# Accumulator-release semaphore rebased: one increment at the start of the Vector program, and shifted thresholds on the Scalar and Tensor engines

A Trainium2 kernel in raw Bass, reviewed for correctness before it was run.

## The reference

~~~python
import math
import jax, jax.numpy as jnp
from jax import lax
import numpy as np
D_MODEL = 2048
BATCH = 1
SEQ = 256
DEPTH = 2
CHUNK = 64
Q_BLOCK = 128
ROPE_THETA = 10000.0
NORM_EPS = 1e-6
HEAD_NORM_EPS = 1e-5
NEG_INF = -1e30
N_EVEN = (DEPTH + 1) // 2
N_ODD = DEPTH // 2
A_WIDTH = D_MODEL // 2
A_HD = 64
A_HEADS = A_WIDTH // A_HD
A_KV = max(1, A_HEADS // 8)
A_GROUP = A_HEADS // A_KV
SWA_WINDOW = 128
SWA_CHUNKS = SWA_WINDOW // CHUNK
B_WIDTH = D_MODEL - A_WIDTH
B_HD = 128
B_HEADS = B_WIDTH // (2 * B_HD)
C_HEADS = 4
C_DK = D_MODEL // 2 // C_HEADS
C_DV = D_MODEL // C_HEADS
C_RANK = 16
GATE_TAU = 16.0
AB_SIZES = (A_HEADS * A_HD, A_KV * A_HD, A_KV * A_HD, A_WIDTH,
            B_HEADS * 2 * B_HD, B_HEADS * 2 * B_HD, B_WIDTH, B_WIDTH)
AB_IN = sum(AB_SIZES)
AB_MIX = A_WIDTH + B_WIDTH
C_SIZES = (C_HEADS * C_DK, C_HEADS * C_DK, C_HEADS * C_DV, C_HEADS * C_DV, C_RANK)
C_IN = sum(C_SIZES)
C_MIX = C_HEADS * C_DV
kernel_name = "chunk_causal_hybrid_swa_diff_gla"
def _split(t, sizes):
    idx = [int(i) for i in np.cumsum(sizes)[:-1]]
    return jnp.split(t, idx, axis=-1)
def _rms(x, g, eps):
    xf = x.astype(jnp.float32)
    y = xf * lax.rsqrt(jnp.mean(xf * xf, axis=-1, keepdims=True) + eps)
    return (y * g.astype(jnp.float32)).astype(x.dtype)
def _rope(x, pos):
    d = x.shape[-1]
    half = d // 2
    inv = ROPE_THETA ** (-jnp.arange(half, dtype=jnp.float32) / half)
    ang = pos.astype(jnp.float32)[:, None] * inv[None, :]
    shape = (1, x.shape[1]) + (1,) * (x.ndim - 3) + (half,)
    cos = jnp.cos(ang).reshape(shape)
    sin = jnp.sin(ang).reshape(shape)
    x1 = x[..., :half].astype(jnp.float32)
    x2 = x[..., half:].astype(jnp.float32)
    return jnp.concatenate([x1 * cos - x2 * sin, x2 * cos + x1 * sin], axis=-1).astype(x.dtype)
def _band(t):
    n_c = t.shape[1]
    parts = []
    for j in range(SWA_CHUNKS - 1, -1, -1):
        pad = [(0, 0)] * t.ndim
        pad[1] = (j, 0)
        parts.append(jnp.pad(t, pad)[:, :n_c])
    return jnp.concatenate(parts, axis=2)
def sliding_window_sink_attention(q, k, v, sinks):
    bn, s_len, _, d = q.shape
    n_c = s_len // CHUNK
    qc = q.reshape(bn, n_c, CHUNK, A_KV, A_GROUP, d)
    kb = _band(k.reshape(bn, n_c, CHUNK, A_KV, d))
    vb = _band(v.reshape(bn, n_c, CHUNK, A_KV, d))
    s = jnp.einsum('bclkgd,bcmkd->bckglm', qc, kb).astype(jnp.float32) * (d ** -0.5)
    shifts = np.arange(SWA_CHUNKS - 1, -1, -1)
    valid = jnp.arange(n_c)[:, None] >= shifts[None, :]
    valid = jnp.repeat(valid, CHUNK, axis=1)
    s = jnp.where(valid[None, :, None, None, None, :], s, NEG_INF)
    sink = sinks.astype(jnp.float32).reshape(A_KV, A_GROUP)[None, None, :, :, None, None]
    sink = jnp.broadcast_to(sink, s.shape[:-1] + (1,))
    p = jax.nn.softmax(jnp.concatenate([s, sink], axis=-1), axis=-1)[..., :-1]
    o = jnp.einsum('bckglm,bcmkd->bclkgd', p.astype(v.dtype), vb)
    return o.reshape(bn, s_len, A_HEADS * d)
def differential_attention(q, k, v, lam, head_gain, lambda_init):
    bn, s_len, h, _, d = q.shape
    n_qb = s_len // Q_BLOCK
    k_chunk = jnp.arange(s_len) // CHUNK
    scale = d ** -0.5
    def block(args):
        qb, qi = args
        s = jnp.einsum('bqhcd,bkhcd->bhcqk', qb, k).astype(jnp.float32) * scale
        q_chunk = (qi * Q_BLOCK + jnp.arange(Q_BLOCK)) // CHUNK
        s = jnp.where(k_chunk[None, :] <= q_chunk[:, None], s, NEG_INF)
        p = jax.nn.softmax(s, axis=-1)
        w = p[:, :, 0] - lam * p[:, :, 1]
        return jnp.einsum('bhqk,bkhv->bqhv', w.astype(v.dtype), v)
    qs = jnp.swapaxes(q.reshape(bn, n_qb, Q_BLOCK, h, 2, d), 0, 1)
    o = lax.map(block, (qs, jnp.arange(n_qb)))
    o = jnp.swapaxes(o, 0, 1).reshape(bn, s_len, h, 2 * d)
    o = _rms(o, head_gain, HEAD_NORM_EPS) * (1.0 - lambda_init)
    return o.reshape(bn, s_len, h * 2 * d)
def hybrid_attention_layer(hn, w_in, w_out, sinks, lq1, lk1, lq2, lk2, head_gain, lambda_init, pos):
    bn, s_len, _ = hn.shape
    aq, ak, av, ag, bq, bk, bv, bg = _split(hn @ w_in, AB_SIZES)
    aq = _rope(aq.reshape(bn, s_len, A_HEADS, A_HD), pos)
    ak = _rope(ak.reshape(bn, s_len, A_KV, A_HD), pos)
    av = av.reshape(bn, s_len, A_KV, A_HD)
    a_out = sliding_window_sink_attention(aq, ak, av, sinks)
    bq = _rope(bq.reshape(bn, s_len, B_HEADS, 2, B_HD), pos)
    bk = _rope(bk.reshape(bn, s_len, B_HEADS, 2, B_HD), pos)
    bv = bv.reshape(bn, s_len, B_HEADS, 2 * B_HD)
    lam = (jnp.exp(jnp.sum(lq1.astype(jnp.float32) * lk1.astype(jnp.float32)))
           - jnp.exp(jnp.sum(lq2.astype(jnp.float32) * lk2.astype(jnp.float32)))
           + lambda_init)
    b_out = differential_attention(bq, bk, bv, lam, head_gain, lambda_init)
    y = jnp.concatenate([a_out * jax.nn.silu(ag), b_out * jax.nn.silu(bg)], axis=-1)
    return y @ w_out
def _gla_chunked(q, k, v, g):
    bn, s_len, h, dk = q.shape
    dv = v.shape[-1]
    n_c = s_len // CHUNK
    q = q.reshape(bn, n_c, CHUNK, h, dk)
    k = k.reshape(bn, n_c, CHUNK, h, dk)
    v = v.reshape(bn, n_c, CHUNK, h, dv)
    b = jnp.cumsum(g.reshape(bn, n_c, CHUNK, h, dk), axis=2)
    b_last = b[:, :, -1:]
    q_e = q * jnp.exp(b)
    k_e = k * jnp.exp(-b)
    k_t = k * jnp.exp(b_last - b)
    causal = jnp.tril(jnp.ones((CHUNK, CHUNK), dtype=bool))
    att = jnp.einsum('bclhd,bcmhd->bchlm', q_e, k_e)
    att = jnp.where(causal, att, 0.0)
    o_intra = jnp.einsum('bchlm,bcmhv->bclhv', att, v)
    decay = jnp.exp(b_last[:, :, 0])
    def step(state, inp):
        qe, kt, vc, dec = inp
        o = jnp.einsum('blhd,bhdv->blhv', qe, state)
        state = state * dec[..., None] + jnp.einsum('blhd,blhv->bhdv', kt, vc)
        return state, o
    s0 = jnp.zeros((bn, h, dk, dv), jnp.float32)
    xs = (jnp.moveaxis(q_e, 1, 0), jnp.moveaxis(k_t, 1, 0),
          jnp.moveaxis(v, 1, 0), jnp.moveaxis(decay, 1, 0))
    _, o_inter = lax.scan(step, s0, xs)
    o = o_intra + jnp.moveaxis(o_inter, 0, 1)
    return o.reshape(bn, s_len, h, dv)
def gla_layer(hn, w_in, w_gate2, gate_b, head_gain, w_out):
    bn, s_len, _ = hn.shape
    q, k, v, r, lr = _split(hn @ w_in, C_SIZES)
    z = lr @ w_gate2 + gate_b
    g = jax.nn.log_sigmoid(z.astype(jnp.float32)) / GATE_TAU
    q = q.reshape(bn, s_len, C_HEADS, C_DK).astype(jnp.float32) * (C_DK ** -0.5)
    k = k.reshape(bn, s_len, C_HEADS, C_DK).astype(jnp.float32)
    v = v.reshape(bn, s_len, C_HEADS, C_DV).astype(jnp.float32)
    g = g.reshape(bn, s_len, C_HEADS, C_DK)
    o = _gla_chunked(q, k, v, g).astype(hn.dtype)
    o = _rms(o, head_gain, HEAD_NORM_EPS).reshape(bn, s_len, C_MIX)
    return (o * jax.nn.silu(r)) @ w_out
def setup_inputs(seed: int = 0) -> dict:
    key = jax.random.key(seed)
    ks = jax.random.split(key, 17)
    f32 = jnp.float32
    nrm = lambda k, shape, s: jax.random.normal(k, shape, f32) * s
    return {
        "x": nrm(ks[0], (BATCH, SEQ, D_MODEL), 1.0),
        "norm_g": 1.0 + nrm(ks[1], (DEPTH, D_MODEL), 0.02),
        "final_g": 1.0 + nrm(ks[2], (D_MODEL,), 0.02),
        "ab_w_in": nrm(ks[3], (N_EVEN, D_MODEL, AB_IN), D_MODEL ** -0.5),
        "ab_w_out": nrm(ks[4], (N_EVEN, AB_MIX, D_MODEL), AB_MIX ** -0.5),
        "a_sinks": nrm(ks[5], (N_EVEN, A_HEADS), 0.5),
        "b_lq1": nrm(ks[6], (N_EVEN, B_HD), 0.1),
        "b_lk1": nrm(ks[7], (N_EVEN, B_HD), 0.1),
        "b_lq2": nrm(ks[8], (N_EVEN, B_HD), 0.1),
        "b_lk2": nrm(ks[9], (N_EVEN, B_HD), 0.1),
        "b_head_g": 1.0 + nrm(ks[10], (N_EVEN, 2 * B_HD), 0.02),
        "c_w_in": nrm(ks[11], (N_ODD, D_MODEL, C_IN), D_MODEL ** -0.5),
        "c_w_gate2": nrm(ks[12], (N_ODD, C_RANK, C_HEADS * C_DK), C_RANK ** -0.5),
        "c_gate_b": nrm(ks[13], (N_ODD, C_HEADS * C_DK), 0.1),
        "c_head_g": 1.0 + nrm(ks[14], (N_ODD, C_DV), 0.02),
        "c_w_out": nrm(ks[15], (N_ODD, C_MIX, D_MODEL), C_MIX ** -0.5),
    }
def reference(x, norm_g, final_g, ab_w_in, ab_w_out, a_sinks, b_lq1, b_lk1, b_lq2, b_lk2,
              b_head_g, c_w_in, c_w_gate2, c_gate_b, c_head_g, c_w_out):
    pos = jnp.arange(x.shape[1])
    h = x
    for l in range(DEPTH):
        hn = _rms(h, norm_g[l], NORM_EPS)
        i = l // 2
        if l % 2 == 0:
            lambda_init = 0.8 - 0.6 * math.exp(-0.3 * l)
            y = hybrid_attention_layer(hn, ab_w_in[i], ab_w_out[i], a_sinks[i],
                                       b_lq1[i], b_lk1[i], b_lq2[i], b_lk2[i],
                                       b_head_g[i], lambda_init, pos)
        else:
            y = gla_layer(hn, c_w_in[i], c_w_gate2[i], c_gate_b[i], c_head_g[i], c_w_out[i])
        h = h + y
    return _rms(h, final_g, NORM_EPS)
_drawn_inputs = setup_inputs
def setup_inputs(seed=0):
    import zlib
    import numpy as np
    out = dict(_drawn_inputs(seed))
    spreads = {}
    factors = {'final_g': 2.769, 'a_sinks': 8.0, 'b_lk2': 3.085, 'b_head_g': 6.511, 'c_head_g': 6.122}
    for name, (base, spread) in spreads.items():
        noise = np.random.default_rng([zlib.crc32(name.encode()), seed]).standard_normal(out[name].shape)
        drawn = base * np.exp(spread * noise) if base else spread * noise
        out[name] = __import__('jax').numpy.asarray(drawn.astype(out[name].dtype))
    for name, factor in factors.items():
        out[name] = (out[name] * factor).astype(out[name].dtype)
    return out
~~~

## The kernel before

This version passed the check below.

Parts that the change does not touch are left out, as marked.

~~~python
import math
from contextlib import ExitStack
import numpy as np
import concourse.bass as bass
from concourse import mybir
F32 = mybir.dt.float32
F32R = mybir.dt.float32r
U32 = mybir.dt.uint32
ALU = mybir.AluOpType
ACT = mybir.ActivationFunctionType
AX_X = mybir.AxisListType.X
P = 128
D = 2048
S = 256
NT = S // P
KT = D // P
CHUNK = 64
A_HD, A_HEADS, A_KV = 64, 16, 2
A_GROUP = A_HEADS // A_KV
B_HD, B_HEADS = 128, 4
B_MAPS = 2 * B_HEADS
C_HEADS, C_DK, C_DV, C_RANK = 4, 256, 512, 16
C_DKS = C_HEADS * C_DK
GATE_TAU = 16.0
THETA = 10000.0
NEG = -1e30
NORM_EPS, HEAD_EPS = 1e-6, 1e-5
LAMBDA_INIT = 0.8 - 0.6 * math.exp(-0.3 * 0)
N = 512
HALVES = 8
UNITS = 4
SPLIT_RING = 4
AQ, AK = 0, A_HEADS * A_HD
AG = AK + 2 * A_KV * A_HD
BQ = AG + D // 2
BK, BV, BG = BQ + 1024, BQ + 2048, BQ + 3072
CQ, CK, CV, CR = 0, C_DKS, 2 * C_DKS, 2 * C_DKS + C_HEADS * C_DV
CLR = CR + C_HEADS * C_DV
BLOCKS = [("kv", 0, "ab_in", AK, 2 * A_KV * A_HD)]
BLOCKS += [(k, c, "ab_in", at + N * c, N) for k, at in (("aq", AQ), ("bq", BQ), ("bk", BK), ("bv", BV), ("ag", AG), ("bg", BG)) for c in range(2)]
BLOCKS += [("out0", c, "ab_out", N * c, N) for c in range(4)]
BLOCKS += [("v", c, "c_in", CV + N * c, N) for c in range(4)]
BLOCKS += [(k, c, "c_in", at + N * c, N) for k, at in (("q", CQ), ("k", CK)) for c in range(2)]
BLOCKS += [("r", c, "c_in", CR + N * c, N) for c in range(4)]
BLOCKS += [("out1", c, "c_out", N * c, N) for c in range(4)]
NB = len(BLOCKS)
POS = {(k, c): p for p, (k, c, _, _, _) in enumerate(BLOCKS, 1)}
_widths = [("ident", P), ("cosA", NT * 32), ("sinA", NT * 32), ("cosB", NT * 64), ("sinB", NT * 64),
           ("mask", 5 * CHUNK), ("tri", P), ("cum64", P), ("rev64", P), ("rev128", CHUNK), ("tail", P)]
CONST_AT, CONST_W = {}, 0
# ... lines 51 to 77 left out
TASKS = []
# ... lines 79 to 132 left out
TASK = {name: k for k, (name, _) in enumerate(TASKS)}
BANKS = 4
# ... lines 135 to 145 left out
def build(nc, x, consts, gains, bhg, chg, final_g, w_ab_in, w_ab_out, w_c_in, w_c_out, sinks, lams,
          gate2, gate_b, out):
    W = {"ab_in": w_ab_in, "ab_out": w_ab_out, "c_in": w_c_in, "c_out": w_c_out}
    with ExitStack() as ctx:
        def sb(name, shape, dt=F32):
            return ctx.enter_context(nc.sbuf_tensor(name, shape, dt))
        def sem(name):
            return ctx.enter_context(nc.semaphore(name))
# ... lines 154 to 163 left out
        sink = sb("sink", [P, A_HEADS])
        small = sb("small", [P, 400])
        tA = sb("tA", [P, NT, N])
        tB = sb("tB", [P, N])
# ... lines 168 to 179 left out
        bq = area(2048, NT, 1024)
        bk = area(4096, NT, 1024)
        pB = area(2048, B_MAPS, 384)
        bv = area(6144, NT, 1024)
# ... lines 184 to 226 left out
        def sm(*shape):
            n = int(np.prod(shape))
            a = small[:, at[0]:at[0] + n]
            at[0] += n
            assert at[0] <= 400
# ... lines 232 to 240 left out
        acc = [[ctx.enter_context(nc.psum_tensor(f"acc{p}{t}", [P, N], F32)) for t in range(NT)] for p in range(2)]
        banks = [ctx.enter_context(nc.psum_tensor(f"task{i}", [P, N], F32)) for i in range(BANKS)]
# ... lines 243 to 248 left out
        half_used = sem("half_used")
        acc_free = sem("acc_free")
        task_ready = sem("task_ready")
        task_free = {"act": sem("task_free_act"), "dve": sem("task_free_dve")}
# ... lines 253 to 277 left out
        def _(sp):
# ... lines 279 to 288 left out
            load("ab_in", AK, 2 * A_KV * A_HD, 1)
            for kind, blocks in (("aq", 2), ("bq", 6), ("ag", 2), ("bg", 2), ("out0", 4), ("v", 4), ("q", 4), ("r", 4), ("out1", 4)):
                p0 = POS[kind, 0]
                _, _, matrix, col0, _ = BLOCKS[p0 - 1]
                with sp.Fori(0, blocks) as b:
# ... lines 294 to 315 left out
                           w_c_in.rearrange("o (k p) n -> (o p) k n", p=P)[:, :, CLR:CLR + C_RANK]).then_inc(gate_in, 16)
            pool.wait_ge(task_ready, TASK[f"SC{C_HEADS - 1}"] + 1)
            pool.dma_start(fg, final_g.broadcast_to([P, D])).then_inc(fg_in, 16)
        @block.scalar
        def _(act):
            A = nc.scalar.activation
            steps = Steps(act, act_step)
            def halves(p, js, extra=None):
                w = width_of(p)
                for j in js:
                    n = (p - 1) * HALVES + j
                    if j % 2 == 0:
                        act.wait_ge(raw_in[j // 2], 16 * p)
                    if n >= SPLIT_RING:
                        act.wait_ge(half_used, n - SPLIT_RING + 1)
                    A(wh[:, j % SPLIT_RING, :, 0:w], raw[:, j // 2, 2 * (j % 2):2 * (j % 2) + 2, 0:w],
                      ACT.Copy).then_inc(hi_done, 1)
                    for _ in range(min(3, len(extra or ()))):
                        extra.pop(0)()
            def task(name):
                act.wait_ge(task_ready, TASK[name] + 1)
                return bank(name)
            def stationary(tag, g):
                for kt in range(KT):
                    A(xTh[:, kt, :], task(f"{tag}{kt}")[:, 0:S], ACT.Copy, scale=gain[:, g, kt:kt + 1]).then_inc(xh_done, 1)
            squares = {"row": 0, "head": 0}
            def square(kind, junk, src, total):
                s = sq_done if kind == "row" else head_sq
                if squares[kind]:
                    act.wait_ge(s, squares[kind])
                A(junk, src, ACT.Square, accum_out=total).then_inc(s, 1)
                squares[kind] += 1
            roots = [0]
            def sqrt(dst, src):
                roots[0] += 1
                act.wait_ge(root_in, roots[0])
                A(dst, src, ACT.Sqrt).then_inc(root_done, 1)
            def sigmoid(p, k):
                gates = [q for q, b in enumerate(BLOCKS[:p - 1], 1) if b[0] in ("ag", "bg", "r")]
                if gates:
                    act.wait_ge(acc_free, gates[-1])
                act.wait_ge(half_used, HALVES * p)
                for t in range(NT):
                    A(tA[:, t, :], acc[p % 2][t][:, :], ACT.Sigmoid, scale=rstd[k][:, t:t + 1]).then_inc(sig_done, 1)
            def copy_out(name, dst):
                A(dst, task(name)[:, :].rearrange("p (a b) -> p a b", b=dst.shape[2]), ACT.Copy).then_inc(task_free["act"], 1)
            jobs = []
            for t in range(NT):
                for h in range(A_HEADS):
                    def exp_a(h=h, t=t):
                        if (h, t) == (0, 0):
                            act.wait_ge(max_ready, 1)
                        cols = slice(0, P) if t == 0 else slice(P, 320)
                        A(pA[:, h, cols], pA[:, h, cols], ACT.Exp, bias=neg_a[:, t, h:h + 1], scale=A_HD ** -0.5,
                          accum_out=sum_a[:, t, h:h + 1]).then_inc(exp_a_done, 1)
                    jobs.append(exp_a)
            def exp_sinks():
                act.wait_ge(max_ready, 2)
                A(ex_a, es_a, ACT.Exp).then_inc(exp_a_done, 1)
            jobs.append(exp_sinks)
            for m in range(B_MAPS):
                for t in range(NT):
                    def exp_b(m=m, t=t):
                        if (m, t) == (0, 0):
                            act.wait_ge(max_ready, 3)
                        cols = slice(0, P) if t == 0 else slice(P, 384)
                        A(pB[:, m, cols], pB[:, m, cols], ACT.Exp, bias=neg_b[:, t, m:m + 1], scale=B_HD ** -0.5,
                          accum_out=sum_b[:, t, m:m + 1]).then_inc(exp_b_done, 1)
                    jobs.append(exp_b)
            def pt_out(name, n):
                b = task(name)
                if n >= 4:
                    act.wait_ge(pt_used, n - 3)
                if n < A_HEADS:
                    A(pT[:, n % 4, 0:S], b[:, 0:S], ACT.Copy)
                    A(pT[0:CHUNK, n % 4, S:384], b[0:CHUNK, S:384], ACT.Copy).then_inc(task_free["act"], 1)
                else:
                    A(pT[:, n % 4, :], b[:, 0:384], ACT.Copy).then_inc(task_free["act"], 1)
            def head_norm(k, h, names, junk, width):
                for t, (name, first) in enumerate(names):
                    square("head", junk, task(name)[:, first:first + width], head[k][0][:, h, t:t + 1])
                sqrt(head[k][2][:, h, :], head[k][1][:, h, :])
            def after_block(p):
                kind, c, _, _, _ = BLOCKS[p - 1]
                if kind == "kv":
                    sqrt(root, mean)
                elif kind in ("ag", "bg"):
                    sigmoid(p, 0)
                elif kind == "r":
                    sigmoid(p, 1)
                elif kind in ("out0", "out1"):
                    act.wait_ge(acc_free, p)
                    for t in range(NT):
                        square("row", junkO, xres[:, t, c * N:(c + 1) * N], ssq[1 if kind == "out0" else 2][:, t, c:c + 1])
            def take_scores():
                copy_out("akT", akT)
                for name, dst in (("aqT", aqT), ("bqT", bqT), ("bkT", bkT)):
                    for g in range(4):
                        copy_out(f"{name}{g}", dst[:, 2 * g:2 * g + 2, :])
            def take_values():
                for h in range(1, A_HEADS, 2):
                    pt_out(f"PA{h}", h)
                for h in range(B_HEADS + 1):
                    if h < B_HEADS and h % 2:
                        pt_out(f"PB{h}", A_HEADS + h)
                    if h:
                        head_norm("B", h - 1, [(f"OB{h - 1}", 0), (f"OB{h - 1}", S)], junkB, S)
            def log_gates():
                for t in range(NT):
                    act.wait_ge(nz_ready, t + 1)
                    steps.did(A(gs[:, t, :], gs[:, t, :], ACT.Exp))
                for t in range(NT):
                    steps.wait(steps.n - NT + 1 + t)
                    A(gs[:, t, :], gs[:, t, :], ACT.Ln, bias=1.0).then_inc(ln_done, 1)
            def decays():
                s = 1.0 / GATE_TAU
                def exp(name, c, *dst, rows=P):
                    b = task(f"{name}{c}")
                    for i, (d, scale) in enumerate(dst):
                        ins = A(d[0:rows, c * N:(c + 1) * N], b[0:rows, :], ACT.Exp, scale=scale)
                    ins.then_inc(task_free["act"], 1)
                for name, dst, rows in (("cum0", ((qe[:, 0, :], s), (ke[:, 0, :], -s)), P), ("rev0", ((a0, s),), P),
                                        ("far0", ((k0, s),), CHUNK), ("cum1", ((qe[:, 1, :], s), (ke[:, 1, :], -s)), P),
                                        ("tail1", ((w1, s),), P)):
                    for c in range(2):
                        exp(name, c, *dst, rows=rows)
            def take_gla():
                for g in range(4):
                    copy_out(f"qeT{g}", qeT[:, 2 * g:2 * g + 2, :])
                for g in range(2):
                    b = task(f"a0T{g}")[:, :].rearrange("p (k c) -> p k c", c=P)
                    A(a0T[:, 4 * g:4 * g + 4, 0:CHUNK], b[:, :, 0:CHUNK], ACT.Copy)
# ... lines 448 to 451 left out
            for p in range(1, NB + 1):
                kind, c, _, _, _ = BLOCKS[p - 1]
                soft = jobs if kind in ("bv", "ag") else None
                halves(p, range(4), soft if (kind, c) != ("bv", 0) else None)
                if p == 1:
# ... lines 457 to 466 left out
                if (kind, c) == ("bv", 0):
                    take_scores()
                if (kind, c) == ("bg", 0):
                    take_values()
                if (kind, c) == ("out0", 0):
                    stationary("y", 1)
                if (kind, c) == ("v", 0):
# ... lines 474 to 492 left out
        def _(dve):
            V = nc.vector
# ... lines 495 to 555 left out
            def after_block(p):
# ... lines 557 to 560 left out
                if kind == "kv":
# ... lines 562 to 574 left out
                    for rows, src, kt in ((slice(0, P), (0, slice(0, P)), 0), (slice(0, CHUNK), (0, slice(CHUNK, P)), 1),
                                          (slice(CHUNK, P), (1, slice(0, CHUNK)), 1), (slice(0, CHUNK), (1, slice(CHUNK, P)), 2)):
                        ins = V.tensor_scalar(av[rows, kt, :], o[src[0]][src[1], P:2 * P], rstd[0][src[1], src[0]:src[0] + 1], None, ALU.mult)
                        if kt != 2:
                            steps.did(ins)
                elif kind in ("aq", "bq", "bk"):
                    name, dst = ("A", aq) if kind == "aq" else ("B", bq if kind == "bq" else bk)
                    for t in range(NT):
                        cos, sin = table(name, t)
# ... lines 584 to 588 left out
                elif kind == "bv":
                    for t in range(NT):
                        ins = V.tensor_scalar(bv[:, t, cols], o[t][:, :], rstd[0][:, t:t + 1], None, ALU.mult)
                elif kind in ("ag", "bg", "r"):
                    n = sum(b[0] in ("ag", "bg", "r") for b in BLOCKS[:p])
                    r = rstd[1 if kind == "r" else 0]
                    for t in range(NT):
                        dve.wait_ge(sig_done, NT * (n - 1) + t + 1)
                        if kind == "ag":
                            ins = V.scalar_tensor_tensor(out=ya[:, t, cols], in0=o[t][:, :], scalar=r[:, t:t + 1],
                                                         in1=tA[:, t, :], op0=ALU.mult, op1=ALU.mult)
                        else:
                            y = (yb if kind == "bg" else on)[:, t, cols]
                            then(V.scalar_tensor_tensor(out=tB[:, :], in0=o[t][:, :], scalar=r[:, t:t + 1],
                                                        in1=tA[:, t, :], op0=ALU.mult, op1=ALU.mult))
                            ins = V.tensor_tensor(y, y, tB[:, :], ALU.mult)
                            if t == 0:
                                then(ins)
                elif kind in ("out0", "out1"):
                    for t in range(NT):
                        ins = V.tensor_tensor(xres[:, t, cols], o[t][:, :], xres[:, t, cols], ALU.add)
# ... lines 610 to 621 left out
                elif kind == "k":
# ... lines 623 to 630 left out
                    ins = V.scalar_tensor_tensor(out=w1[early, cols], in0=o[1][early, :], scalar=rstd[1][early, 1:2],
                                                 in1=w1[early, cols], op0=ALU.mult, op1=ALU.mult)
                ins.then_inc(acc_free, 1)
            def masked(name, out_, src, mask_, total):
                return V.tensor_tensor_reduce(out=out_, in0=src, in1=mask_, scale=1.0, scalar=-3.0e38, op0=ALU.add,
# ... lines 636 to 709 left out
            def take_gate_inputs():
                emptied(V.tensor_copy(lrT[0:C_RANK, :], task("lr")[0:C_RANK, 0:S]))
                dve.wait_ge(gate_in, 48)
                for t in range(NT):
                    for c in range(2):
                        cols = slice(c * N, (c + 1) * N)
                        emptied(V.scalar_tensor_tensor(out=zs[:, t, cols], in0=task(f"z{t}{c}")[:, :], scalar=rstd[1][:, t:t + 1],
                                                       in1=gb[:, cols], op0=ALU.mult, op1=ALU.add))
                    wait_free(dve, f"z{t}1")
                    V.scalar_tensor_tensor(out=gs[:, t, :], in0=zs[:, t, :], scalar=-1.0, in1=zs[:, t, :],
                                           op0=ALU.mult, op1=ALU.min).then_inc(nz_ready, 1)
            def log_sigmoid():
                for t in range(NT):
                    dve.wait_ge(ln_done, t + 1)
                    V.scalar_tensor_tensor(out=gs[:, t, :], in0=zs[:, t, :], scalar=0.0, in1=gs[:, t, :],
                                           op0=ALU.min, op1=ALU.subtract).then_inc(gate_ready, 1)
            def take_gla():
                for g in range(4):
                    emptied(V.tensor_copy(keT[:, 2 * g:2 * g + 2, :], task(f"keT{g}")[:, :].rearrange("p (k c) -> p k c", c=S)))
                for g in range(2):
                    emptied(V.tensor_copy(w1T[:, 4 * g:4 * g + 4, :], task(f"w1T{g}")[:, :].rearrange("p (k c) -> p k c", c=P)))
                b = task("SC0")
                then(V.memset(att, 0.0))
                for h in range(C_HEADS):
                    b = task(f"SC{h}")
                    for t in range(NT):
                        steps.did(V.copy_predicated(att[:, h, t * P:(t + 1) * P], tri, b[:, t * P:(t + 1) * P]))
                    emptied(V.tensor_copy(att[:, h, S:384], b[:, S:384]))
                for h in range(C_HEADS):
                    dve.wait_ge(head_sq, NT * (B_HEADS + h + 1))
                    head_norm("C", h, C_DV)
                    for t in range(NT):
                        emptied(V.tensor_scalar(on[:, t, h * N:(h + 1) * N], task(f"OC{h}{t}")[:, :],
                                                head["C"][4][:, h, t:t + 1], None, ALU.mult))
            def final_gain(c):
                dve.wait_ge(fg_in, 16)
                dve.wait_ge(sq_done, NT * (1 + 4 + c + 1))
                cols = slice(c * N, (c + 1) * N)
                return V.tensor_tensor(xres[:, :, cols], xres[:, :, cols],
                                       fg[:, cols].unsqueeze(1).broadcast_to([P, NT, N]), ALU.mult)
            dve.wait_ge(small_in, 9 * 16)
            steps.did(V.memset(gain[:, 1, 0:8], 1.0))
            steps.did(V.tensor_scalar(gain[:, 1, 8:16].rearrange("p (h k) -> p h k", k=2),
                                      hg[:, 0:2].unsqueeze(1).broadcast_to([P, B_HEADS, 2]), 1.0 - LAMBDA_INIT, None, ALU.mult))
            V.tensor_copy(gain[:, 3, :].rearrange("p (h k) -> p h k", k=4),
                          hg[:, 2:6].unsqueeze(1).broadcast_to([P, C_HEADS, 4])).then_inc(gain_ready, 1)
            for i in range(2):
                ins = V.tensor_tensor_reduce(out=tB[:, i * B_HD:(i + 1) * B_HD], in0=lam_in[:, 2 * i, :], in1=lam_in[:, 2 * i + 1, :],
                                             scale=1.0, scalar=0.0, op0=ALU.mult, op1=ALU.add, accum_out=lam_sum[:, i:i + 1])
                if i == 0:
                    then(ins)
            ins.then_inc(lam_summed, 1)
            dve.wait_ge(lam_exped, 1)
            then(V.tensor_tensor(lam, lam_exp[:, 0:1], lam_exp[:, 1:2], ALU.subtract))
            then(V.tensor_scalar(lam, lam, LAMBDA_INIT, None, ALU.add))
            for p in range(1, NB + 1):
                kind, c, _, _, _ = BLOCKS[p - 1]
                extra = jobs if (kind, c) == ("ag", 1) else None
                halves(p, range(4), extra)
                if p == 1:
                    stationary("x", 0)
                else:
                    after_block(p - 1)
                if (kind, c) == ("bv", 0):
                    take_scores()
                if (kind, c) == ("bg", 0):
                    while jobs:
                        jobs.pop(0)()
                    take_values()
                if (kind, c) == ("out0", 0):
                    stationary("y", 1)
                if (kind, c) == ("v", 0):
                    dve.wait_ge(sq_done, NT * (1 + 4))
                    row_norm(1)
                    then(V.tensor_scalar(rq, rstd[1], C_DK ** -0.5, None, ALU.mult))
                    stationary("h", 2)
                if (kind, c) == ("v", 1):
                    dve.wait_ge(lr_hi, 1)
                    V.tensor_tensor(lrl[:, 0:KT * C_RANK], lrw, lrh[:, 0:KT * C_RANK].bitcast(F32), ALU.subtract).then_inc(lr_split, 1)
                if (kind, c) == ("v", 2):
                    take_gate_inputs()
                if (kind, c) == ("r", 0):
                    take_gla()
                if (kind, c) == ("out1", 0):
                    stationary("u", 3)
                if kind == "out1" and c >= 2:
                    steps.did(final_gain(c - 2))
                halves(p, range(4, 8), extra)
                if (kind, c) == ("v", 2):
                    log_sigmoid()
            after_block(NB)
            steps.did(final_gain(2))
            dve.wait_ge(sq_done, NT * (1 + 4 + 4))
            row_norm(2)
            final_gain(3).then_inc(scale_ready, 1)
            dve.wait_ge(scale_ready, 1)
            V.tensor_scalar(xres[:, 0, :], xres[:, 0, :], rstd[2][:, 0:1], None, ALU.mult).then_inc(fin[0], 1)
        @block.tensor
        def _(pe):
            MM = nc.tensor.matmul
            def half(p, j, par, w, tag):
                pe.wait_ge(lo_done, p * HALVES + (j + 1 - HALVES))
                wait_free(pe, f"{tag}{2 * j + 1}")
                for kt in (2 * j, 2 * j + 1):
                    high, low = (a[:, j % SPLIT_RING, kt % 2, 0:w] for a in (wh, wl))
                    for t in range(NT):
                        o = acc[par][t][:, 0:w]
                        tokens = slice(t * P, (t + 1) * P)
                        MM(o, xTh[:, kt, tokens], high, start=kt == 0, stop=False)
                        MM(o, xTh[:, kt, tokens], low, start=False, stop=False)
                        ins = MM(o, xTl[:, kt, tokens], high, start=False, stop=kt == KT - 1)
                ins.then_inc(half_used, 1)
            def two_blocks(p, par, tag):
                for i in range(2):
                    pe.wait_ge(acc_free, p + (i - 2))
                    for j in range(HALVES):
                        half(p + i, j, (par + i) % 2, N, tag)
            def pairs(kind, n, tag):
                p0 = POS[kind, 0]
                if n == 1:
                    two_blocks(p0, p0 % 2, tag)
                    return
                with pe.Fori(0, n) as i:
                    two_blocks(i * 2 + p0, p0 % 2, tag)
            def begin(name):
                k = TASK[name]
                if k >= BANKS:
                    wait_free(pe, TASKS[k - BANKS][0])
                return bank(name)
            def done(ins):
                ins.then_inc(task_ready, 1)
            def turn(name, sources, rows=P):
                b = begin(name)
                for i, s in enumerate(sources):
                    ins = nc.tensor.transpose(b[:, i * rows:(i + 1) * rows], s, ident[0:rows, 0:rows])
                done(ins)
            def first_pair(p, w, tag, tile, blocks):
                def turns(kts):
                    for kt in kts:
                        turn(f"{tag}{kt}", [tile(kt, t) for t in range(NT)])
                turns(range(4))
                for i in range(blocks):
                    if p + i > 2:
                        pe.wait_ge(acc_free, p + i - 2)
                    for j in range(HALVES):
                        half(p + i, j, (p + i) % 2, w, tag)
                        if i == 0 and j < 3:
                            turns(range(4 * j + 4, 4 * j + 8))
            pe.wait_ge(consts_in, 16)
            for i in range(4):
                pe.wait_ge(x_in[i], 16)
            first_pair(1, width_of(1), "x", lambda kt, t: xres[:, t, kt * P:(kt + 1) * P], 1)
            pairs("aq", 3, "x")
            pe.wait_ge(acc_free, POS["bk", 1])
            turn("akT", [akr[:, t, g, :, :].rearrange("p a d -> p (a d)") for g in range(A_KV) for t in range(NT)])
            def turn_heads(name, g, src):
                turn(f"{name}{g}", [src[:, t, h * P:(h + 1) * P] for h in (2 * g, 2 * g + 1) for t in range(NT)])
            def scores_a(h):
                b = begin(f"SA{h}")
                wait_free(pe, f"aqT{h // 4}")
                rows = slice(A_HD * (h % 2), A_HD * (h % 2) + A_HD)
                MM(b[:, 0:P], aqT[rows, h // 2, 0:P], akT[rows, h // A_GROUP, 0:P], start=True, stop=True)
                done(MM(b[:, P:320], aqT[rows, h // 2, P:S], akT[rows, h // A_GROUP, CHUNK:S], start=True, stop=True))
            for g in range(4):
                turn_heads("aqT", g, aq)
                if g:
                    for h in range(4 * g - 4, 4 * g):
                        scores_a(h)
            for g in range(4):
                turn_heads("bqT", g, bq)
                if g == 0:
                    for h in range(12, 16):
                        scores_a(h)
            for g in range(4):
                turn_heads("bkT", g, bk)
            for m in range(B_MAPS):
                b = begin(f"SB{m}")
                wait_free(pe, f"bkT{m // 2}")
                MM(b[:, 0:P], bqT[:, m, 0:P], bkT[:, m, 0:P], start=True, stop=True)
                done(MM(b[:, P:384], bqT[:, m, P:S], bkT[:, m, :], start=True, stop=True))
            pairs("bv", 2, "x")
            pe.wait_ge(acc_free, POS["ag", 1])
            pe.wait_ge(exp_a_done, NT * A_HEADS)
            def values_a(h):
                wait_free(pe, f"PA{h}")
                g, slot = h // A_GROUP, pT[:, h % 4, :]
                cols = slice((h % A_GROUP) * A_HD, (h % A_GROUP + 1) * A_HD)
                vals = av[:, :, g * A_HD:(g + 1) * A_HD]
                MM(acc[g][0][:, cols], slot[:, 0:P], vals[:, 0, :], start=True, stop=True)
                MM(acc[g][1][:, cols], slot[:, P:S], vals[:, 1, :], start=True, stop=False)
                MM(acc[g][1][:, cols], slot[0:CHUNK, S:384], vals[0:CHUNK, 2, :], start=False, stop=True).then_inc(pt_used, 1)
            for h in range(A_HEADS + 1):
                if h < A_HEADS:
                    b = begin(f"PA{h}")
                    nc.tensor.transpose(b[:, 0:P], pA[:, h, 0:P], ident)
                    nc.tensor.transpose(b[:, P:S], pA[:, h, P:S], ident)
                    done(nc.tensor.transpose(b[0:CHUNK, S:384], pA[:, h, S:320], ident))
                if h:
                    values_a(h - 1)
            def values_b(h):
                b = begin(f"OB{h}")
                wait_free(pe, f"PB{h}")
                slot, cols = pT[:, (A_HEADS + h) % 4, :], slice(h * S, (h + 1) * S)
                MM(b[:, 0:S], slot[:, 0:P], bv[:, 0, cols], start=True, stop=True)
                MM(b[:, S:2 * S], slot[:, P:S], bv[:, 0, cols], start=True, stop=False)
                ins = MM(b[:, S:2 * S], slot[:, S:384], bv[:, 1, cols], start=False, stop=True)
                done(ins)
            for h in range(B_HEADS + 1):
                if h < B_HEADS:
                    pe.wait_ge(w_ready, NT * (h + 1))
                    turn(f"PB{h}", [pB[:, 2 * h, i * P:(i + 1) * P] for i in range(3)])
                if h:
                    values_b(h - 1)
            pe.wait_ge(pv_free, NT * A_KV)
            pairs("bg", 1, "x")
            pe.wait_ge(acc_free, POS["bg", 1])
            p = POS["out0", 0]
            first_pair(p, N, "y", lambda kt, t: (ya if kt < 8 else yb)[:, t, kt % 8 * P:(kt % 8 + 1) * P], 2)
            pairs2 = POS["out0", 2]
            two_blocks(pairs2, pairs2 % 2, "y")
            pe.wait_ge(acc_free, POS["out0", 3])
            first_pair(POS["v", 0], N, "h", lambda kt, t: xres[:, t, kt * P:(kt + 1) * P], 2)
            pe.wait_ge(lr_split, 1)
            pe.wait_ge(lr_pad, 2)
            b = begin("lr")
            for kt in range(KT):
                cols = slice(C_RANK * kt, C_RANK * kt + 80)
                for i, (wgt, a) in enumerate(((lrh, xTh), (lrh, xTl), (lrl, xTh))):
                    ins = MM(b[0:80, 0:S], wgt[:, cols], a[:, kt, :], start=kt + i == 0, stop=kt == KT - 1 and i == 2)
            done(ins)
            wait_free(pe, "lr")
            pe.wait_ge(gate_in, 48)
            for t in range(NT):
                for c in range(2):
                    done(MM(begin(f"z{t}{c}")[:, :], lrT[0:C_RANK, t * P:(t + 1) * P], g2[0:C_RANK, c * N:(c + 1) * N],
                            start=True, stop=True))
            two_blocks(POS["v", 2], POS["v", 2] % 2, "h")
            pe.wait_ge(gate_ready, NT)
            for name, t, mat, rows in (("cum0", 0, "cum64", P), ("rev0", 0, "rev64", P), ("far0", 0, "rev128", CHUNK),
                                       ("cum1", 1, "cum64", P), ("tail1", 1, "tail", P)):
                for c in range(2):
                    done(MM(begin(f"{name}{c}")[0:rows, :], c_(mat), gs[:, t, c * N:(c + 1) * N], start=True, stop=True))
            pairs("q", 2, "h")
            pe.wait_ge(acc_free, POS["k", 1])
            for name, src in (("qeT", qe), ("keT", ke)):
                for g in range(4):
                    turn_heads(name, g, src)
            for name, src in (("a0T", a0), ("w1T", w1)):
                for g in range(2):
                    turn(f"{name}{g}", [src[:, k * P:(k + 1) * P] for k in range(4 * g, 4 * g + 4)])
            turn("k0T", [k0[0:CHUNK, k * P:(k + 1) * P] for k in range(8)], rows=CHUNK)
            wait_free(pe, "w1T1")
            wait_free(pe, "k0T")
            for h in range(C_HEADS):
                b = begin(f"SC{h}")
                ks = (2 * h, 2 * h + 1)
                for t in range(NT):
                    first = t * P
                    for i, k in enumerate(ks):
                        MM(b[:, first:first + P], keT[:, k, first:first + P], qeT[:, k, first:first + P], start=i == 0, stop=i == 1)
                    decayed = a0T if t == 0 else w1T
                    for i, k in enumerate(ks):
                        MM(b[0:CHUNK, first + CHUNK:first + P], decayed[:, k, 0:CHUNK], qeT[:, k, first + CHUNK:first + P],
                           start=i == 0, stop=i == 1)
                for i, k in enumerate(ks):
                    MM(b[:, S:S + CHUNK], kkT[:, k, :], qeT[:, k, P:P + CHUNK], start=i == 0, stop=i == 1)
                for i, k in enumerate(ks):
                    ins = MM(b[:, S + CHUNK:384], kkT[:, k, :], w1T[:, k, CHUNK:P], start=i == 0, stop=i == 1)
                done(ins)
            for h in range(C_HEADS):
                cols = slice(h * C_DV, (h + 1) * C_DV)
                b = begin(f"OC{h}0")
                wait_free(pe, f"SC{h}")
                done(MM(b[:, :], att[:, h, 0:P], v[:, 0, cols], start=True, stop=True))
                b = begin(f"OC{h}1")
                MM(b[:, :], att[:, h, S:384], v[:, 0, cols], start=True, stop=False)
                done(MM(b[:, :], att[:, h, P:S], v[:, 1, cols], start=False, stop=True))
            pairs("r", 2, "h")
            pe.wait_ge(acc_free, POS["r", 3])
            first_pair(POS["out1", 0], N, "u", lambda kt, t: on[:, t, kt * P:(kt + 1) * P], 2)
            two_blocks(POS["out1", 2], POS["out1", 2] % 2, "u")
def kernel(**inputs):
    import concourse.bacc as bacc
    from concourse.bass_utils import run_bass_kernel_spmd
    a = {k: np.ascontiguousarray(i) for k, i in inputs.items()}
    arrays = {
        "x": a["x"],
        "consts": constants(),
        "norm_g": np.ascontiguousarray(a["norm_g"].reshape(2, KT, P).transpose(0, 2, 1)),
        "b_head_g": np.ascontiguousarray(a["b_head_g"].reshape(2, P).T),
        "c_head_g": np.ascontiguousarray(a["c_head_g"].reshape(4, P).T),
        "final_g": a["final_g"].reshape(1, D),
        "ab_w_in": a["ab_w_in"], "ab_w_out": a["ab_w_out"], "c_w_in": a["c_w_in"], "c_w_out": a["c_w_out"],
        "a_sinks": a["a_sinks"], "lq1": a["b_lq1"], "lk1": a["b_lk1"], "lq2": a["b_lq2"], "lk2": a["b_lk2"],
        "gate2": a["c_w_gate2"].reshape(C_RANK, C_DKS), "gate_b": a["c_gate_b"].reshape(1, C_DKS),
    }
    nc = bacc.Bacc("TRN2", target_bir_lowering=False, num_devices=1)
    d = {k: nc.dram_tensor(f"in_{k}", i.shape, mybir.dt.from_np(i.dtype), kind="ExternalInput").ap() for k, i in arrays.items()}
    out = nc.dram_tensor("out", (1, S, D), F32, kind="ExternalOutput").ap()
    build(nc, d["x"], d["consts"], [d["norm_g"][i] for i in range(2)], d["b_head_g"], d["c_head_g"], d["final_g"],
          d["ab_w_in"], d["ab_w_out"], d["c_w_in"], d["c_w_out"], d["a_sinks"],
          [d[k] for k in ("lq1", "lk1", "lq2", "lk2")], d["gate2"], d["gate_b"], out)
    r = run_bass_kernel_spmd(nc, [{f"in_{k}": i for k, i in arrays.items()}], core_ids=[0])
    return r.results[0]["out"]
~~~

## The change

The change makes `acc_free` count from one instead of zero. The Vector engine gives a first increment from a one-column memset at the start of its program, and each wait on the semaphore asks for one more. "Block p has left its accumulators" becomes `acc_free >= p + 1`, so the first block of a looped pair waits on a real increment instead of on zero. Data flow, banks and arithmetic stay as they were.

~~~diff
--- before.py
+++ after.py
@@ -352,9 +352,9 @@
                 A(dst, src, ACT.Sqrt).then_inc(root_done, 1)
             def sigmoid(p, k):
                 gates = [q for q, b in enumerate(BLOCKS[:p - 1], 1) if b[0] in ("ag", "bg", "r")]
                 if gates:
-                    act.wait_ge(acc_free, gates[-1])
+                    act.wait_ge(acc_free, gates[-1] + 1)
                 act.wait_ge(half_used, HALVES * p)
                 for t in range(NT):
                     A(tA[:, t, :], acc[p % 2][t][:, :], ACT.Sigmoid, scale=rstd[k][:, t:t + 1]).then_inc(sig_done, 1)
             def copy_out(name, dst):
@@ -403,9 +403,9 @@
                     sigmoid(p, 0)
                 elif kind == "r":
                     sigmoid(p, 1)
                 elif kind in ("out0", "out1"):
-                    act.wait_ge(acc_free, p)
+                    act.wait_ge(acc_free, p + 1)
                     for t in range(NT):
                         square("row", junkO, xres[:, t, c * N:(c + 1) * N], ssq[1 if kind == "out0" else 2][:, t, c:c + 1])
             def take_scores():
                 copy_out("akT", akT)
@@ -746,8 +746,9 @@
                 dve.wait_ge(sq_done, NT * (1 + 4 + c + 1))
                 cols = slice(c * N, (c + 1) * N)
                 return V.tensor_tensor(xres[:, :, cols], xres[:, :, cols],
                                        fg[:, cols].unsqueeze(1).broadcast_to([P, NT, N]), ALU.mult)
+            V.memset(small[:, 399:400], 0.0).then_inc(acc_free, 1)
             dve.wait_ge(small_in, 9 * 16)
             steps.did(V.memset(gain[:, 1, 0:8], 1.0))
             steps.did(V.tensor_scalar(gain[:, 1, 8:16].rearrange("p (h k) -> p h k", k=2),
                                       hg[:, 0:2].unsqueeze(1).broadcast_to([P, B_HEADS, 2]), 1.0 - LAMBDA_INIT, None, ALU.mult))
@@ -820,9 +821,9 @@
                         ins = MM(o, xTl[:, kt, tokens], high, start=False, stop=kt == KT - 1)
                 ins.then_inc(half_used, 1)
             def two_blocks(p, par, tag):
                 for i in range(2):
-                    pe.wait_ge(acc_free, p + (i - 2))
+                    pe.wait_ge(acc_free, p + (i - 1))
                     for j in range(HALVES):
                         half(p + i, j, (par + i) % 2, N, tag)
             def pairs(kind, n, tag):
                 p0 = POS[kind, 0]
@@ -849,9 +850,9 @@
                         turn(f"{tag}{kt}", [tile(kt, t) for t in range(NT)])
                 turns(range(4))
                 for i in range(blocks):
                     if p + i > 2:
-                        pe.wait_ge(acc_free, p + i - 2)
+                        pe.wait_ge(acc_free, p + i - 1)
                     for j in range(HALVES):
                         half(p + i, j, (p + i) % 2, w, tag)
                         if i == 0 and j < 3:
                             turns(range(4 * j + 4, 4 * j + 8))
@@ -859,9 +860,9 @@
             for i in range(4):
                 pe.wait_ge(x_in[i], 16)
             first_pair(1, width_of(1), "x", lambda kt, t: xres[:, t, kt * P:(kt + 1) * P], 1)
             pairs("aq", 3, "x")
-            pe.wait_ge(acc_free, POS["bk", 1])
+            pe.wait_ge(acc_free, POS["bk", 1] + 1)
             turn("akT", [akr[:, t, g, :, :].rearrange("p a d -> p (a d)") for g in range(A_KV) for t in range(NT)])
             def turn_heads(name, g, src):
                 turn(f"{name}{g}", [src[:, t, h * P:(h + 1) * P] for h in (2 * g, 2 * g + 1) for t in range(NT)])
             def scores_a(h):
@@ -887,9 +888,9 @@
                 wait_free(pe, f"bkT{m // 2}")
                 MM(b[:, 0:P], bqT[:, m, 0:P], bkT[:, m, 0:P], start=True, stop=True)
                 done(MM(b[:, P:384], bqT[:, m, P:S], bkT[:, m, :], start=True, stop=True))
             pairs("bv", 2, "x")
-            pe.wait_ge(acc_free, POS["ag", 1])
+            pe.wait_ge(acc_free, POS["ag", 1] + 1)
             pe.wait_ge(exp_a_done, NT * A_HEADS)
             def values_a(h):
                 wait_free(pe, f"PA{h}")
                 g, slot = h // A_GROUP, pT[:, h % 4, :]
@@ -921,14 +922,14 @@
                 if h:
                     values_b(h - 1)
             pe.wait_ge(pv_free, NT * A_KV)
             pairs("bg", 1, "x")
-            pe.wait_ge(acc_free, POS["bg", 1])
+            pe.wait_ge(acc_free, POS["bg", 1] + 1)
             p = POS["out0", 0]
             first_pair(p, N, "y", lambda kt, t: (ya if kt < 8 else yb)[:, t, kt % 8 * P:(kt % 8 + 1) * P], 2)
             pairs2 = POS["out0", 2]
             two_blocks(pairs2, pairs2 % 2, "y")
-            pe.wait_ge(acc_free, POS["out0", 3])
+            pe.wait_ge(acc_free, POS["out0", 3] + 1)
             first_pair(POS["v", 0], N, "h", lambda kt, t: xres[:, t, kt * P:(kt + 1) * P], 2)
             pe.wait_ge(lr_split, 1)
             pe.wait_ge(lr_pad, 2)
             b = begin("lr")
@@ -949,9 +950,9 @@
                                        ("cum1", 1, "cum64", P), ("tail1", 1, "tail", P)):
                 for c in range(2):
                     done(MM(begin(f"{name}{c}")[0:rows, :], c_(mat), gs[:, t, c * N:(c + 1) * N], start=True, stop=True))
             pairs("q", 2, "h")
-            pe.wait_ge(acc_free, POS["k", 1])
+            pe.wait_ge(acc_free, POS["k", 1] + 1)
             for name, src in (("qeT", qe), ("keT", ke)):
                 for g in range(4):
                     turn_heads(name, g, src)
             for name, src in (("a0T", a0), ("w1T", w1)):
@@ -984,9 +985,9 @@
                 b = begin(f"OC{h}1")
                 MM(b[:, :], att[:, h, S:384], v[:, 0, cols], start=True, stop=False)
                 done(MM(b[:, :], att[:, h, P:S], v[:, 1, cols], start=False, stop=True))
             pairs("r", 2, "h")
-            pe.wait_ge(acc_free, POS["r", 3])
+            pe.wait_ge(acc_free, POS["r", 3] + 1)
             first_pair(POS["out1", 0], N, "u", lambda kt, t: on[:, t, kt * P:(kt + 1) * P], 2)
             two_blocks(POS["out1", 2], POS["out1", 2] % 2, "u")
 def kernel(**inputs):
     import concourse.bacc as bacc
~~~

## The check

The check is the build for the chip, then a run in the instruction-level simulator with its race detector on. The run must end, and the outputs must be finite and agree with the reference within bounds. The ways it can end:

A. it passes
B. a data race: two accesses to the same memory (SBUF, PSUM or DRAM) that nothing orders, a PSUM bank conflict among them
C. a semaphore race: a wait that different increments can meet, or an increment or clear that is not ordered with a wait and can change what the wait sees
D. deadlock or hang: instructions wait on each other for ever, whether the build finds the cycle, the simulator stops, or the run times out
E. NaN or inf turns up in an output or on the way
F. wrong values: finite, but they differ from the reference by more than the check allows
G. a read of memory that was never written or still holds another tile's data, or an access out of bounds
H. the build refuses the kernel: no space, an operand or instruction that the hardware rules do not allow, or a check of the builder such as low-precision accumulation
I. the chip stops the program with an error

## The review, before the run

**Meaning of the count.** `BLOCKS` gives kv=1, aq=2-3, bq=4-5, bk=6-7, bv=8-9, ag=10-11, bg=12-13, out0=14-17, v=18-21, q=22-23, k=24-25, r=26-29, out1=30-33. The Vector engine adds one per block at `ins.then_inc(acc_free, 1)`. It now also adds one at `V.memset(small[:, 399:400], 0.0).then_inc(acc_free, 1)`. After block p the value is p+1, and it ends at 34.

**PSUM accumulators on the Tensor engine.** Block p writes `acc[p % 2]`, so block p-2 must have been drained, which needs `acc_free >= p-1`.
- `two_blocks` waits for `p + (i - 1)` before block p+i. This is exact, both with a constant p and with `i * 2 + p0` in `Fori`.
- For aq, block 2 waits for 1, which the memset alone meets. Block 3 waits for 2, which is the memset plus kv. Block 3 reuses kv's `acc[1]`, so this is the required order.
- On later trips bq waits for 3 and 4, and bk for 5 and 6.
- `first_pair` waits for `p + i - 1` under `if p + i > 2`. Out0 waits for 13 and 14, v for 17 and 18, out1 for 29 and 30. Block 1 is exempt and has no earlier owner.

**Phase waits on the Tensor engine.** The waits after bk, ag, bg, out0, k and r become 8, 12, 14, 18, 26 and 30, each the last block plus one. The wait of 12 still lets `values_a` reuse both accumulator pairs only after ag has been drained. The wait of 18 still orders the residual update of out0 before its transposes.

**Scalar engine.** `sigmoid` reuses `tA` and waits for `gates[-1] + 1`: 11 for block 11, 12 for block 12, 14 for block 26. Block 10 has no earlier gate and no wait. The `square` after out0 and out1 waits for `p + 1`, so `xres` is read after the add. For p=33 that is 34, reached by `after_block(NB)`, which precedes the Vector wait on `sq_done`.

**Deadlock.** The memset stands before `dve.wait_ge(small_in, 9 * 16)` and depends on nothing. Every other threshold and the count behind it moved by one together, so the wait graph is the old one plus an edge that is met at once.

**Semaphore order.** All increments of `acc_free` come from the Vector engine in program order. No clear is visible. The memset and the kv drain cannot swap, so a wait for 1 or for 2 has one possible source.

**The memset itself.** It is a single fp32 column in SBUF on 128 partitions, with no alignment or dtype trouble. It stays out of `steps`, so that count is unchanged.

**Least trusted place.** Column 399 of `small` is the doubtful one. `sm` hands out columns from zero under `assert at[0] <= 400`, and its callers are left out. If the total were exactly 400, the last column would belong to a real statistic. The early memset could then race a DMA load, or meet another engine's write with no order. The visible softmax, row and head statistics can be estimated in the high three hundreds, and 400 looks like a rounded capacity. A late statistic there would also be overwritten before use, and the waits already in place might order the two. This suspicion is reduced, not closed, because no shown line gives the final value of `at[0]`.

The second doubt is an `acc_free` wait in an omitted part, for example before the gate loads on the pool queue. An unshifted one would release one block early and race. Every visible wait has moved, and the Tensor program is shown in full.

**Numerics and layout.** No operand, mask, scale, shape or accumulation flag changed.

Chances: A 0.88, B 0.06, C 0.01, D 0.01, E 0.01, F 0.01, G 0.005, H 0.01, I 0.005.
Forecast: A

## The result

The version passed the check.

## Which parts matter

Each of these was run through the same check:

- the change without its part at lines 407 to 750 (from `act.wait_ge(acc_free, p)`) of the kernel before: deadlocked ("DeadlockException: Deadlock detected! / simulate(): machine quiescent with 29 timeline(s) still parked — deadlock: /   core 0 I-1879: parked on SemWait { wait: SyncWait { sync_type: semaphore, id: 116, ant_name: Some("task_ready"), wait_mode: sem_ge_imm, wait_value: Some(20), wait_reg: None }, receive_overhead_ns: 7 }")
- the change without its part at lines 824 to 853 (from `pe.wait_ge(acc_free, p + (i - 2))`) of the kernel before: passed the check
- the change without its part at lines 863 to 891 (from `pe.wait_ge(acc_free, POS["bk", 1])`) of the kernel before: passed the check

## Why

**The count and the thresholds moved together.** The Vector engine adds one to `acc_free` in `V.memset(small[:, 399:400], 0.0).then_inc(acc_free, 1)` and one per block at `ins.then_inc(acc_free, 1)`. After block p the value is p+1, and after all 33 blocks it is 34. Every visible wait asks for one more than before. The memset stands ahead of `dve.wait_ge(small_in, 9 * 16)` and waits for nothing.

**The first increment is load-bearing.** The first run left out the memset and the `p + 1` before `square`, and kept the other raised thresholds. It deadlocked. The counts place the stop as follows.

- Tensor order: the bk blocks, then `pe.wait_ge(acc_free, POS["bk", 1] + 1)`, which is 8, then the transposes and scores.
- Vector order: in the trip for block 8, `after_block(p - 1)` drains block 7, then `take_scores()` runs. The drain of block 8 comes only in the next trip.
- Without the memset the count stands at 7 when the Vector engine enters `take_scores()`. The Tensor engine waits for an eighth increment that lies behind it.
- The report names `task_ready` at 20. Counting `done` calls on the Tensor engine gives 16 for x, then akT, aqT0, aqT1, SA0. The twentieth is SA0, behind the wait for 8.

The report does not print which engine each timeline belongs to, so this placing rests on the count.

**The accumulator waits seem to have a second guard.** With the waits in `two_blocks` and `first_pair` left one too low, the check still passed. The likely reason is `pe.wait_ge(lo_done, p * HALVES + (j + 1 - HALVES))`. For j = 0 it asks for the first half of block p. The Vector loop runs `after_block(p - 1)` between `halves(p, range(4), extra)` and `halves(p, range(4, 8), extra)`. So the first half of block p follows the drain of block p-2 in program order. The line that increments `lo_done` is left out.

**So do the waits after bk and ag.** With these at 7 and 11, the check also passed.

- For bk, `begin("bkT0")` needs the bank of the task four earlier, SA15. The Scalar `take_scores` does not take the SA tasks, so the Vector engine must. Its own `take_scores()`, whose body is left out, runs after the drain of block 7.
- For ag, `values_a` waits on `wait_free(pe, f"PA{h}")`. The Scalar engine takes only odd heads. The even ones, PA0 first, would be drained by the Vector engine after `after_block(11)`.

**A slip that looks less protected (not run alone).** If `act.wait_ge(acc_free, p + 1)` before `square` had stayed at `p` with the memset present, it would be met once block p-1 was drained. The Scalar engine could then read `xres` while the Vector engine still adds block p into it. No second order is visible. The run that reverted this wait also removed the memset, so it does not test this case.

**What stays open.** No run left the waits of `sigmoid`, or those after bg, out0, k and r, unshifted. The pass shows that the write to column 399 of `small` raised no race and did no harm that the check could see. It does not show the final value of `at[0]`, so it does not tell whether that column is spare.

## On a chip

The simulator pass covers the timing it modelled and nothing was run on a chip. The Trainium skill's page "PSUM — Partial Sum Buffer" says the hardware does not arbitrate between two engines in one bank and quadrant but raises `PSUM_COLLISION`, so the accumulator hand-over has to be ordered there too. That it is ordered rests here on the code and the passing check.

## The review in hindsight

The forecast was right. The deciding step was the count: "After block p the value is p+1, and it ends at 34", matched against each raised threshold, together with the memset preceding any wait on its engine. The first run confirms how much that increment matters.

There is one real flaw. The review said of an unshifted wait in an omitted part that it "would release one block early and race". Two runs left whole groups of visible waits unshifted and passed, so a slip of one need not race; neither run tests an omitted wait. The review wrote that the reuse of an accumulator "needs `acc_free >= p-1`" and named no other order. The line `pe.wait_ge(lo_done, p * HALVES + (j + 1 - HALVES))`, set beside the Vector loop with its `after_block(p - 1)` between two `halves` calls, suggests a second order before any run. The doubt about column 399 was fairly left open, and the run does not settle the layout.

## What to carry to other kernels

When a semaphore is rebased, list its increments in program order and set every wait against the new count. Thresholds raised without the extra increment deadlocked here. Thresholds left one too low passed in two groups, so a pass does not prove each wait right: look for what else orders the same accesses before calling a wait needed or a slip fatal.
